# A change to a kernel

A Trainium2 kernel in raw Bass. Each change is traced through the code before it is run; then its result is given, and at the end why.

## The inputs

From the reference program:

~~~python
D_MODEL = 1024
BATCH = 1
SEQ = 256
DEPTH = 2
CHUNK = 64
D_MIX = D_MODEL
GM_WIDTH = D_MIX // 2
GM_HEADS = 8
GM_HEAD_DIM = GM_WIDTH // GM_HEADS
GM_BLOCK = 128
SB_WIDTH = D_MIX - GM_WIDTH
SB_HEADS = 8
SB_HEAD_DIM = SB_WIDTH // SB_HEADS
SB_BLOCK = 128
IN_COLS = 2 * GM_WIDTH + 3 * SB_WIDTH
PEER_HEADS = 8
PEER_QUERY_DIM = 256
PEER_HALF = PEER_QUERY_DIM // 2
N_KEYS = 128
N_EXPERTS = N_KEYS * N_KEYS
PEER_TOPK = 16
PEER_BLOCK = 128
ADA_SCALE = 0.5
EPS = 1e-6
N_EVEN = (DEPTH + 1) // 2
N_ODD = DEPTH // 2
D_FF = 2816
FFN_RES = 0.5
NORM_EPS = 1e-6
POOL_WINDOWS = (2, 4, 8, 16)
N_POOL_GROUPS = 4
POOL_WIDTH = D_MODEL // 2
POOL_GROUP = POOL_WIDTH // N_POOL_GROUPS
CONV_WIDTH = D_MODEL // 2
CONV_KERNEL = 31
AB_IN = POOL_WIDTH + 2 * CONV_WIDTH
AB_OUT = POOL_WIDTH + CONV_WIDTH
N_HEADS = 16
HEAD_DIM = 64
ATTN_WIDTH = N_HEADS * HEAD_DIM
N_IDX_HEADS = 8
IDX_DIM = 64
TOPK_MAX = 256
Q_BLOCK = 128
C_IN = sum(C_SPLITS)
REL_BUCKETS = 32
REL_MAX_DIST = 128
def setup_inputs(seed=0):
    out = dict(first_inputs(seed))
    for name, value in second_inputs(seed + 1).items():
        if name != "x":
            out[name + "_2"] = value
    for name, value in third_inputs(seed + 2).items():
        if name != "x":
            out[name + "_3"] = value
    return out
def setup_inputs(seed=0):
    import zlib
    import numpy as np
    out = dict(_drawn_inputs(seed))
    spreads = {}
    factors = {'d_skip_3': 2.758}
    for name, (base, spread) in spreads.items():
        noise = np.random.default_rng([zlib.crc32(name.encode()), seed]).standard_normal(out[name].shape)
        drawn = base * np.exp(spread * noise) if base else spread * noise
        out[name] = __import__('jax').numpy.asarray(drawn.astype(out[name].dtype))
    for name, factor in factors.items():
        out[name] = (out[name] * factor).astype(out[name].dtype)
    return out
~~~

## The kernel

This version passes the check below. Parts that the changes do not touch are left out, as marked.

~~~python
from collections import namedtuple
from contextlib import ExitStack, contextmanager
import math
import numpy as np
import concourse.bass as bass
from concourse import mybir
ALU = mybir.AluOpType
ACT = mybir.ActivationFunctionType
AX = mybir.AxisListType
F32 = mybir.dt.float32
F32R = mybir.dt.float32r
I32 = mybir.dt.int32
U32 = mybir.dt.uint32
P = 128
D = 1024
KT = D // P
SEQ = 256
NB = SEQ // P
# ... lines 19 to 24 left out
FF_STEPS = DFF // FF_COLS
EPS = 1e-6
# ... lines 27 to 30 left out
TOPK = 16
# ... lines 32 to 35 left out
PAIR = 2
URING = 10
VRING = 10
NDIAG = 14
# ... lines 40 to 49 left out
def shape_constants():
    i = np.arange(P)
    eye = np.eye(P)
    before = i[:, None] < i[None, :]
    upto = i[:, None] <= i[None, :]
    strict3 = np.concatenate([before, np.ones((P, P)), before], 1)
    count = np.minimum(np.arange(SEQ)[None] + 1, np.array([2, 4, 8, 16])[:, None])
# ... lines 57 to 93 left out
class Program:
# ... lines 95 to 102 left out
    def place(self):
        nc = self.nc
        consts, where = shape_constants()
        self.X = self.sb("X", [P, NB, D])
        self.hT = self.sb("hT", [P, KT, SEQ])
        self.ring = self.sb("ring", [P, RING, SLOT])
        self.cst = self.sb("cst", [P, consts.shape[1]])
        def table(name):
            lo, hi = where[name]
# ... lines 112 to 115 left out
        self.after = table("after")
# ... lines 117 to 122 left out
        self.neghalf = table("neghalf")
# ... lines 124 to 126 left out
        self.ms = self.sb("ms", [P, NB])
        self.rstd = self.sb("rstd", [P, NB])
        self.mu = self.sb("mu", [P, NB])
        self.negmu = self.sb("negmu", [P, NB])
        self.xn = self.sb("xn", [P, NB, D])
# ... lines 132 to 134 left out
        self.modA = self.sb("modA", [P, 2, KT])
        self.gate = self.sb("gate", [P, 2, D])
        self.PS = self.ctx.enter_context(nc.psum_tensor("PS", [P, 8, BANK], F32))
        self.banks = [[nc.alloc_semaphore(f"stage{b}_{i}") for i in range(24)] for b in range(2)]
        self.w_landed = [nc.alloc_semaphore(f"w_landed{i}") for i in range(RING)]
        self.w_used = nc.alloc_semaphore("w_used")
# ... lines 141 to 143 left out
        self.v_landed = [nc.alloc_semaphore(f"v_landed{i}") for i in range(VRING)]
# ... lines 145 to 154 left out
    def plan(self):
# ... lines 156 to 186 left out
        for l in range(2):
            stages.append((f"ffn1_{l}", ffn(a["ffn1_w_gate_2"][l], a["ffn1_w_up_2"][l], a["ffn1_w_down_2"][l])))
            if l == 0:
                stages += [("ab_in", lin(a["ab_w_in_2"][0], full(1536))),
                           ("ab_out", lin(a["ab_w_out_2"][0], full(D)))]
            else:
                stages += [("c_in", lin(a["c_w_in_2"][0], [(3072, 512), [(3584, 64), (3584, 64), (3648, 8)]] + full(3072))),
                           ("c_out", lin(a["c_w_out_2"][0], full(D)))]
            stages.append((f"ffn2_{l}", ffn(a["ffn2_w_gate_2"][l], a["ffn2_w_up_2"][l], a["ffn2_w_down_2"][l])))
        w3 = a["w_in_3"]
        stages += [("ffn1_3", ffn(a["ffn1_w_gate_3"], a["ffn1_w_up_3"], a["ffn1_w_down_3"])),
                   ("ssm_in", lin(w3, [(6144, 32)] + [(2048 + c, 512) for c in range(0, 4096, 512)])),
                   ("ssm_z", lin(w3, full(2048) + [(6176, 512), (6688, 512)])),
                   ("ssm_out", lin(a["w_ssm_out_3"], full(D))),
                   ("att_in", lin(w3, [(7200 + c, 512) for c in range(0, 2048, 512)])),
                   ("att_out", lin(a["w_att_out_3"], full(D)) + lin(w3, [(9248 + c, 512) for c in range(0, 2048, 512)])),
                   ("mix3_out", lin(a["w_o_3"], full(D))),
                   ("ffn2_3", ffn(a["ffn2_w_gate_3"], a["ffn2_w_up_3"], a["ffn2_w_down_3"]))]
        self.chunks, self.chunk_end = [], {}
        for name, chunks in stages:
            self.chunks += chunks
            self.chunk_end[name] = len(self.chunks)
        self.landed_at, total = [], [0] * RING
        for n, chunk in enumerate(self.chunks):
# ... lines 211 to 217 stand in the diff
        side_first, first = self.side_issued, self.issued
# ... lines 219 to 224 stand in the diff
            kind, what = self.chunks[n]
            if kind == "lin":
                for at, w, width, src in what:
                    dst = slot[:, 0:4 * width].rearrange("p (k n) -> p k n", k=4)[:, :, at:at + w]
                    sp.dma_start(dst, src).then_inc(self.w_landed[n % RING], 16)
            else:
                dst = slot.rearrange("p (k n) -> p k n", k=2)
                sp.dma_start(dst, what).then_inc(self.w_landed[n % RING], 16)
        self.load_side(sp, side_last)
        self.issued = max(first, last)
# ... lines 235 to 238 left out
    def load_side(self, sp, upto):
        for n in range(self.side_issued, upto):
            if n >= SIDE_RING:
                sp.wait_ge(self.side_used, n - SIDE_RING + 1)
            l, g, k, h = self.side_chunks[n]
            c = (SIDE_GROUP * g + h) * SIDE_COLS
            sp.dma_start(self.side_ring[:, n % SIDE_RING, :],
                         self.a["ada_w"][l, k * P:(k + 1) * P, c:c + SIDE_COLS]).then_inc(self.side_landed[n % SIDE_RING], 16)
        self.side_issued = max(self.side_issued, upto)
    def sum_side(self, ve, count):
# ... lines 249 to 258 left out
        self.side_taken += count
# ... lines 260 to 269 left out
    def place_side(self, ctx, count):
        self.side_ring = self.sb("ada_ring", [P, SIDE_RING, SIDE_COLS], ctx=ctx)
        self.side_acc = self.sb("ada_sums", [P, 6, D], ctx=ctx)
        self.side_end += count
    def take(self, pe):
        n = self.taken
        self.taken += 1
# ... lines 277 to 283 stand in the diff
        self.base = self.taken
        names = names.split()
        assert len(names) <= len(mine)
        with nc.Block(no_gpsimd_drain=True) as block:
            @block.gpsimd
            def _(pool):
                nc.gpsimd.sem_clear(range(other[0].num, other[-1].num + 1))
# ... lines 291 to 297 stand in the diff
        for b in range(NB):
            nc.vector.tensor_tensor_reduce(self.xn[:, b, :], self.X[:, b, :], self.X[:, b, :], 1.0 / D, EPS,
                                           ALU.mult, ALU.add, self.ms[:, b:b + 1])
        nc.vector.drain().then_inc(S.n_ms, 1)
        ve.wait_ge(S.n_rstd, 1)
        for b in range(NB):
            nc.vector.tensor_scalar(self.xn[:, b, :], self.X[:, b, :], self.rstd[:, b:b + 1], None,
                                    ALU.mult).then_inc(S.n_xn, 1)
        if between:
            between()
        self.evacuate_tiles(ve, nc.vector, S, 1, scale, shift)
    def norm_gpsimd(self, pool, S):
        pool.wait_ge(S.n_ms, 1)
        self.nc.gpsimd.tensor_tensor(self.rstd[:], self.ms[:], self.neghalf[:, 0:NB], ALU.pow).then_inc(S.n_rstd, 1)
    def norm_tensor(self, pe, S, src=None):
        nc = self.nc
        for b in range(NB):
            pe.wait_ge(S.n_xn, b + 1)
            for g in range(2):
                for j in range(4):
                    k = 4 * g + j
# ... lines 319 to 325 stand in the diff
                for j in range(4):
                    k = 4 * g + j
                    out = self.hT[:, k, b * P:(b + 1) * P]
                    src = self.PS[:, 4 + 2 * b + g, j * P:(j + 1) * P]
                    bias = shift[:, k:k + 1] if shift is not None else 0.0
                    if odd:
                        if shift is None:
                            ins = ops.tensor_scalar(out, src, scale[:, k:k + 1], None, ALU.mult)
                        else:
                            ins = ops.tensor_scalar(out, src, scale[:, k:k + 1], bias, ALU.mult, ALU.add)
                    elif shift is None:
# ... lines 337 to 343 stand in the diff
    def project(self, pe, S, jobs, actT, kts, first=0):
        nc = self.nc
        for j, (kind, w) in enumerate(jobs, first):
            pair = 2 * (j % 2)
            if j >= 2:
                pe.wait_ge((S.p_free0, S.p_free1)[j % 2], 2 * (j // 2))
            for g in range(kts // 4):
# ... lines 351 to 364 left out
                ins.then_inc(self.w_used, 1)
    def leave(self, eng, j, per=2):
        eng.wait_ge(self.w_used, self.base + (j + 1) * per)
# ... lines 368 to 371 left out
    def load_constants(self):
        nc, a = self.nc, self.a
        with ExitStack() as ctx, self.stage("rows turned turned_out") as (block, S):
# ... lines 375 to 386 left out
            def _(sp):
                sp.wait_ge(loads, 16 * len(dmas))
# ... lines 389 to 427 left out
    def ffn(self, name, gain=None, layer_norm=None):
        nc = self.nc
        with ExitStack() as ctx, self.stage(
# ... lines 431 to 444 left out
            last = 3 * FF_STEPS - 1
# ... lines 446 to 448 left out
            def count(n, i, per):
# ... lines 450 to 457 left out
            def up(pe, c, i, parity, half, head=False):
                pe.wait_ge(S.w_lo, count(c + 1, i, 3 * WINDOWS))
                parts = [x.rearrange("p (k n) -> p k n", k=4) for x in halves(c)]
                order = [(kk, b) for b in range(NB) for kk in range(4)] if head else [(kk, b) for kk in range(4) for b in range(NB)]
                for kk, b in order:
                    k, tok = 4 * half + kk, slice(b * P, (b + 1) * P)
                    if head and kk == 0:
                        pe.wait_ge(S.hT_split, 2 * half + b + 1)
                    ins = product(self.PS[:, 2 * parity + b, :], [hT_hi[:, k, tok], hT_lo[:, k, tok]],
                                  [x[:, kk, :] for x in parts], k == 0, k == KT - 1)
                ins.then_inc(self.w_used, 1)
            def turn(pe, s, i, parity):
                pe.wait_ge(S.hid_ready, count(s + 1, i, WINDOWS))
# ... lines 471 to 475 left out
            def down(pe, s, c, i, first=False):
                pe.wait_ge(S.w_lo, count(c + 1, i, 3 * WINDOWS))
                pe.wait_ge(S.hid_lo, count(s + 1, i, WINDOWS))
# ... lines 479 to 488 left out
                ins.then_inc(self.w_used, 1)
            @block.tensor
            def _(pe):
# ... lines 492 to 497 left out
                for g in range(2):
                    for b in range(NB):
# ... lines 500 to 503 left out
                        ins.then_inc(S.n_tr, 1)
# ... lines 505 to 516 left out
            def _(act):
                def hi(c, i=None):
                    act.wait_ge(self.w_landed[(base + c) % RING], landed(c, i))
                    if c >= SPLIT:
                        act.wait_ge(self.w_used, count(base + c - SPLIT + 1, i, 3 * WINDOWS))
                    nc.scalar.copy(halves(c)[0], self.ring[:, (base + c) % RING, :]).then_inc(S.w_hi, 1)
                def silu_step(s, i, used):
                    act.wait_ge(self.w_used, count(base + used, i, 3 * WINDOWS))
# ... lines 525 to 527 left out
                    else:
                        if s == 0:
                            act.wait_ge(S.n_rstd, 1)
# ... lines 531 to 533 left out
                def hid_hi(s, i):
                    act.wait_ge(S.hid_turned, count(s + 1, i, WINDOWS))
                    nc.scalar.copy(hidT_hi[:].rearrange("p t n -> p (t n)"), self.PS[:, 2 * (s % 2), :]).then_inc(S.hid_hi, 1)
# ... lines 537 to 548 left out
                for g in range(2):
                    for b in range(NB):
                        act.wait_ge(S.n_tr, 2 * g + b + 1)
# ... lines 552 to 573 left out
            def _(ve):
                def lo(c, i=None):
                    ve.wait_ge(S.w_hi, count(c + 1, i, 3 * WINDOWS))
                    slot = self.ring[:, (base + c) % RING, :]
                    nc.vector.tensor_tensor(halves(c)[1], slot, halves(c)[0], ALU.subtract).then_inc(S.w_lo, 1)
                def window(s, i):
                    ve.wait_ge(S.silu_done, count(s + 1, i, WINDOWS))
# ... lines 581 to 591 left out
                    ve.wait_ge(S.hid_hi, count(s + 1, i, WINDOWS))
# ... lines 593 to 718 left out
    def mixer(self, l):
        nc, a = self.nc, self.a
        with ExitStack() as ctx:
            U = self.sb("gelu_u", [P, NB, HALF], ctx=ctx)
            V = self.sb("gelu_v", [P, NB, HALF], ctx=ctx)
            QT = self.sb("stick_qT", [P, 4, SEQ], ctx=ctx)
# ... lines 725 to 729 left out
            side = nc.alloc_semaphore(f"mixer_side{l}")
            group = KT * SIDE_GROUP
            bias = self.col("ada_b")[:, 6 * KT * l:]
            with self.stage("n_ms n_rstd n_xn n_tr n_hT p_free0 p_free1", f"mix_in{l}", side=2 * group) as (block, S):
# ... lines 734 to 754 left out
                def _(ve):
# ... lines 756 to 761 left out
                    for j, dst, scale in ((2, QT, 0.125), (3, KT_, 1.0)):
                        count = left * 5 // 8 if j == 2 else left // 2
# ... lines 764 to 773 left out
            with ExitStack() as inner, self.stage("scores sp keep summed expo att pv wT wT_out v_ms v_rstd v_hat gated gated_out gate_sum gate_out ada_sum",
                            side=0 if l == 0 else None) as (block, S):
# ... lines 776 to 780 left out
                AHEAD = 4
                z_banks = (0, 1, 6, 7)
                ab = self.sb("stick_abs", [P, AHEAD, W3], ctx=inner)
                sp = self.sb("stick_softplus", [P, AHEAD, W3], ctx=inner)
# ... lines 785 to 789 left out
                def _(pe):
                    def scores(h):
                        r, t, Z = 64 * (h % 2), h // 2, self.PS[:, z_banks[h % AHEAD], :]
                        if h >= AHEAD:
                            pe.wait_ge(S.expo, h - AHEAD + 1)
                        nc.tensor.matmul(Z[:, 0:SEQ], KT_[r:r + 64, t, 0:P], QT[r:r + 64, t, :], start=True, stop=False,
                                         skip_group_check=True)
                        nc.tensor.matmul(Z[:, SEQ:W3], KT_[r:r + 64, t, P:SEQ], QT[r:r + 64, t, P:SEQ], start=False,
                                         stop=False, skip_group_check=True).then_inc(S.scores, 1)
# ... lines 799 to 814 left out
                    pe.wait_ge(side, 64)
# ... lines 816 to 843 left out
                def _(act):
                    def log_keep(h):
                        i = h % AHEAD
                        act.wait_ge(S.scores, h + 1)
# ... lines 848 to 851 left out
                        nc.scalar.activation(sp[:, i, :], sp[:, i, :], ACT.Ln, bias=1.0).then_inc(S.sp, 1)
                    def weights(h):
# ... lines 854 to 865 left out
                def _(ve):
                    def keeps(h):
                        i = h % AHEAD
                        ve.wait_ge(S.sp, h + 1)
# ... lines 870 to 879 left out
                    def gate_inputs():
# ... lines 881 to 884 left out
                        nc.vector.tensor_scalar(vms[:], vms[:], 1.0 / 64, EPS, ALU.mult, ALU.add).then_inc(S.v_ms, 1)
# ... lines 886 to 909 left out
                    for h in range(HEADS):
                        if h == 1:
                            ve.wait_ge(side, 64)
# ... lines 913 to 930 left out
                def _(pool):
                    pool.wait_ge(S.v_ms, 1)
                    nc.gpsimd.tensor_tensor(vrs[:], vms[:], self.neghalf[:, 0:NB * HEADS], ALU.pow).then_inc(S.v_rstd, 1)
            with self.stage("n_ms n_rstd n_xn n_tr n_hT p_free0 p_free1 summed columns", f"mix_out{l}",
                            side=group if l == 0 else None) as (block, S):
# ... lines 936 to 940 left out
                def _(pe):
                    self.norm_tensor(pe, S, src=Y)
                    pe.wait_ge(S.n_hT, self.N_HT)
# ... lines 944 to 949 left out
                def _(act):
                    act.wait_ge(S.n_xn, 1)
# ... lines 952 to 956 left out
                def _(ve):
# ... lines 958 to 962 left out
                    nc.vector.drain().then_inc(S.n_ms, 1)
                    ve.wait_ge(S.n_rstd, 1)
                    for i in range(4):
                        ins = nc.vector.tensor_scalar(halves[:, i, :], halves[:, i, :], rs4[:, i:i + 1], None, ALU.mult)
                        if i % 2:
                            ins.then_inc(S.n_xn, 1)
# ... lines 969 to 974 left out
                def _(pool):
                    pool.wait_ge(S.n_ms, 1)
                    nc.gpsimd.tensor_tensor(rs4[:], ms4[:], self.neghalf[:, 0:4], ALU.pow).then_inc(S.n_rstd, 1)
# ... lines 978 to 994 left out
    def peer(self, l):
        nc, a = self.nc, self.a
        with ExitStack() as ctx:
            N2 = 2 * HEADS
            keys = self.sb("peer_keys", [P, 2, P], ctx=ctx)
            keysT = self.sb("peer_keysT", [P, 2, P], ctx=ctx)
# ... lines 1001 to 1003 left out
            side = nc.alloc_semaphore(f"peer_side{l}")
# ... lines 1005 to 1019 left out
            shifted = self.sb("gate_shifted", [P, PAIR, TOPK], ctx=ctx)
# ... lines 1021 to 1024 left out
                start.append(len(item_of))
                item_of += [p] * (TOPK * heads)
            slots = len(item_of)
            def column(n):
                p = item_of[n]
# ... lines 1030 to 1035 stand in the diff
                for half in range(2):
                    c = slice(8 * half, 8 * half + 8)
                    for i in range(n):
                        nc.vector.max(values[:, i, c], src[:, i, :])
                    nc.vector.drain()
# ... lines 1041 to 1045 left out
                    if half == 0:
# ... lines 1047 to 1061 left out
            def pairs(ve, S, p):
# ... lines 1063 to 1066 left out
                if p > 0:
                    ve.wait_ge(S.expd, p)
                nc.vector.tensor_tensor(shifted[:, r], ts[:, r], ts[:, r, 0:1].to_broadcast([P, heads, TOPK]),
                                        ALU.subtract).then_inc(S.shifted, 1)
# ... lines 1071 to 1077 left out
                for s in range(2):
# ... lines 1079 to 1085 left out
                    nc.vector.tensor_reduce(found[:, s, r], pick[:, r], AX.X, ALU.add)
# ... lines 1087 to 1092 left out
                nc.vector.tensor_scalar(E[:, b, columns(p)], idf[:, i], float(l * P * P), None, ALU.add).then_inc(S.ids, 1)
            def gates(ve, S, p):
                b, h, heads = work[p]
                ve.wait_ge(S.expd, p + 1)
                g = G[:, b, columns(p)].rearrange("p (h k) -> p h k", h=heads)
                r = slice(0, heads)
                nc.vector.tensor_reduce(sums[:, r], g, AX.X, ALU.add)
# ... lines 1100 to 1102 left out
                nc.vector.tensor_tensor(g, g, rsum[:, r].unsqueeze(2).to_broadcast([P, heads, TOPK]), ALU.mult)
                nc.vector.drain()
            def exponentials(act, S, p):
                b, h, heads = work[p]
                act.wait_ge(S.shifted, p + 1)
# ... lines 1108 to 1115 stand in the diff
                acc = QT[:, 0].rearrange("p t n -> p (t n)")
                rest = QT[:, 1].rearrange("p t n -> p (t n)")
                spare = self.xn[:].rearrange("p b d -> p (b d)")
                dots, wts = spare[:, 0:P], spare[:, P:2 * P]
                diag = spare[:, 2 * P:].rearrange("p (d n) -> p d n", n=P)
                shift = self.mod[:, 3 * KT:4 * KT]
# ... lines 1122 to 1135 stand in the diff
                                                       start=True, stop=True)
                            ins.then_inc(S.scores, 1)
                    def back(b):
                        for k in range(KT):
                            ins = nc.tensor.transpose(H[b][:, k * P:(k + 1) * P], self.hT[:, k, b * P:(b + 1) * P], self.ident)
                        ins.then_inc(S.back, 1)
                    self.norm_tensor(pe, S)
                    pe.wait_ge(side, 32)
# ... lines 1144 to 1169 stand in the diff
                    back(1)
                    pe.wait_ge(S.p_free0, 4)
                    pe.wait_ge(S.p_free1, 4)
                    for r, n in enumerate(summed):
                        b, m = work[item_of[n]][0], l * slots + n
                        if r % 2 == 0:
                            pe.wait_ge(S.diag, r // 2 + 1)
                        pe.wait_ge(*slot_landed(self.v_landed, VRING, m))
                        for h in range(2):
                            ins = nc.tensor.matmul(self.PS[:, 2 * b + h, :], diag[:, r % NDIAG, :],
                                                   rowsV[:, m % VRING, h * BANK:(h + 1) * BANK],
                                                   start=(n % (slots // NB) == 0),
                                                   stop=(n == slots // NB - 1 or n == summed[-1]), skip_group_check=True)
                        if r % 2 == 1 or r == len(summed) - 1:
                            ins.then_inc(self.v_used, 1)
                @block.scalar
# ... lines 1186 to 1204 stand in the diff
                    collect(0, 2, 4, 2)
                    exponentials(act, S, 0)
                    for j in range(1, parts):
                        self.leave(act, j)
                        if j >= 2:
                            act.wait_ge(S.scores, 2 * j)
                        for e in range(2):
                            queries(j, e)
                        nc.scalar.drain().then_inc(S.queries, 1)
                        collect(j, 0, LISTS, 2 * j + 2)
                        if j == 2:
                            exponentials(act, S, 1)
                    for p, (b, h, heads) in enumerate(work):
                        c = columns(p)
                        act.wait_ge(S.dots, p + 1)
                        nc.scalar.activation(wts[:, c], dots[:, c], ACT.Gelu_apprx_tanh).then_inc(S.gelu, 1)
                        act.wait_ge(S.weights, p + 1)
                        for n in range(start[p], start[p] + TOPK * heads):
                            if n not in tail:
# ... lines 1224 to 1226 left out
                                ins = nc.scalar.activation(diag[:, r % NDIAG, :], self.ident, ACT.Copy,
                                                           scale=wts[:, column(n):column(n) + 1])
                                if r % 2 == 1 or r == len(summed) - 1:
                                    ins.then_inc(S.diag, 1)
# ... lines 1231 to 1233 left out
                def _(ve):
                    def weigh(p):
                        c = columns(p)
                        ve.wait_ge(S.gelu, p + 1)
                        nc.vector.tensor_tensor(wts[:, c], wts[:, c], G[:, work[p][0], c], ALU.mult)
                        nc.vector.drain().then_inc(S.weights, 1)
                    def products(p, ahead):
                        b, h, heads = work[p]
                        size = TOPK * heads
                        for i in range(size):
                            n = start[p] + i
                            m, e = l * slots + n, column(n)
                            ve.wait_ge(*slot_landed(self.u_landed, URING, m))
# ... lines 1247 to 1256 left out
                        nc.vector.drain().then_inc(S.dots, 1)
                    def choose(p):
                        b, h, heads = work[p]
                        ve.wait_ge(S.score_out, collected(b, h + heads - 1))
                        yield from lists(p)
                        yield from pairs(ve, S, p)
                    def residual(b):
                        sums = self.PS[:, 2 * b:2 * b + 2, :]
                        pair = acc.rearrange("p (h n) -> p h n", h=2)
                        ve.wait_ge(self.v_used, used + -(-sum(n < (b + 1) * slots // NB for n in summed) // 2))
                        if b == 1:
                            nc.vector.tensor_tensor(rest.rearrange("p (h n) -> p h n", h=2), sums,
                                                    rest.rearrange("p (h n) -> p h n", h=2), ALU.add)
                            nc.vector.drain()
                            nc.vector.tensor_tensor(acc, rest, self.gate[:, 1, :], ALU.mult)
                        else:
                            nc.vector.tensor_tensor(pair, sums, self.gate[:, 1, :].rearrange("p (h n) -> p h n", h=2), ALU.mult)
# ... lines 1274 to 1280 stand in the diff
                        pass
                    for p, (b, h, heads) in enumerate(work):
                        if h == 0:
                            ve.wait_ge(S.back, b + 1)
# ... lines 1285 to 1288 left out
                    for i, n in enumerate(tail):
                        m, e = l * slots + n, column(n)
                        ve.wait_ge(*slot_landed(self.v_landed, VRING, m))
                        row = rowsV[:, m % VRING, :]
# ... lines 1293 to 1296 left out
                        ins.then_inc(S.tail, 1)
# ... lines 1298 to 1300 left out
                def _(pool):
                    def gather(n, table, rows, ring, landed):
                        m = l * slots + n
                        pool.indirect_dma_start(rows[:, m % ring, :], None, a[table].rearrange("l n d -> (l n) d"),
                                                bass.IndirectOffsetOnAxis(ap=E[:, work[item_of[n]][0], column(n):column(n) + 1], axis=0)
                                                ).then_inc(landed[m % ring], 16)
                    def gather_u(n):
                        m = l * slots + n
                        if n == start[item_of[n]]:
                            pool.wait_ge(S.ids, item_of[n] + 1)
# ... lines 1311 to 1314 left out
                    def gather_v(n):
                        before = [i for i in (n - VRING, n + 1 - VRING) if i >= 0]
                        if any(i in summed for i in before):
                            pool.wait_ge(self.v_used, used + summed.index(max(i for i in before if i in summed)) // 2 + 1)
                        if any(i in tail for i in before):
# ... lines 1320 to 1326 stand in the diff
                        if n + 2 >= start[item_of[v]] + TOPK * work[item_of[v]][2] + VLAG:
                            gather_v(v)
                            v += 2
                    for v in range(v, slots, 2):
                        gather_v(v)
    def pool_conv(self):
        nc, a = self.nc, self.a
        PAD = KERN - 1
        with ExitStack() as ctx:
# ... lines 1336 to 1341 left out
            side = nc.alloc_semaphore("pool_w_landed")
            gain = self.col("mix_norm_2")[:, 0:KT]
            with self.stage("n_ms n_rstd n_xn n_tr n_hT p_free0 p_free1 sig", "ab_in") as (block, S):
                @block.tensor
                def _(pe):
                    self.norm_tensor(pe, S)
                    pe.wait_ge(S.n_hT, self.N_HT)
                    self.project(pe, S, [("F", 512)] * 3, self.hT, KT)
                @block.scalar
                def _(act):
                    act.dma_start(pw[:], a["pool_w_2"][0].rearrange("g c d -> c g d")).then_inc(side, 16)
# ... lines 1353 to 1373 left out
            with self.stage("diag conv_pe pool_in pool_mm pool_out mean_mm centred var_mm c_var c_rstd c_diag c_spread zn conv_out sq") as (block, S):
# ... lines 1375 to 1379 left out
                NDIAG = 8
                diag = self.sb("tap_diag", [P, NDIAG, P], ctx=ctx)
# ... lines 1382 to 1386 left out
                def _(act):
                    n = 0
                    for c in (2, 3):
                        for j in range(KERN):
                            if n >= NDIAG:
                                act.wait_ge(S.conv_pe, n - NDIAG + 1)
                            nc.scalar.activation(diag[:, n % NDIAG, :], self.ident, ACT.Copy, scale=taps[:, j, c:c + 1]).then_inc(S.diag, 1)
# ... lines 1394 to 1401 left out
                def _(pe):
                    n = 0
                    for c in (2, 3):
                        for j in range(KERN):
                            pe.wait_ge(S.diag, n + 1)
# ... lines 1407 to 1409 left out
                        if c == 2:
                            pe.wait_ge(side, 16)
# ... lines 1412 to 1431 left out
                def _(ve):
# ... lines 1433 to 1458 left out
                    scale = self.col("pool_scale_2")
# ... lines 1460 to 1469 left out
                    nc.vector.tensor_scalar(self.ms[:], self.PS[:, 5, 0:NB], 1.0 / HALF, EPS, ALU.mult, ALU.add).then_inc(S.c_var, 1)
# ... lines 1471 to 1477 left out
                def _(pool):
                    pool.wait_ge(S.c_var, 1)
                    nc.gpsimd.tensor_tensor(self.rstd[:], self.ms[:], self.neghalf[:, 0:NB], ALU.pow).then_inc(S.c_rstd, 1)
# ... lines 1481 to 1489 left out
    def attention(self, block, S, ctx, heads, dh, QT, KT_, V, mask, bias, YT):
        nc = self.nc
        W3 = 3 * P
        AHEAD = 4
# ... lines 1494 to 1503 left out
        def _(pe):
            def scores(h):
                L, r, t = self.PS[:, logit_banks[h % AHEAD], :], rows(h), h // per
                if h >= AHEAD:
                    pe.wait_ge(S.a_masked, h - AHEAD + 1)
                nc.tensor.matmul(L[:, 0:P], QT[r, t, 0:P], KT_[r, t, 0:P], start=True, stop=(bias is None), skip_group_check=True)
                ins = nc.tensor.matmul(L[:, P:W3], QT[r, t, P:SEQ], KT_[r, t, :], start=False, stop=(bias is None), skip_group_check=True)
                if bias is not None:
                    nc.tensor.matmul(L[:, 0:P], self.anti, bias[:, h, P:SEQ], start=False, stop=True, skip_group_check=True)
                    ins = nc.tensor.matmul(L[:, P:W3], self.anti, bias[:, h, :], start=False, stop=True, skip_group_check=True)
                ins.then_inc(S.a_scores, 1)
# ... lines 1515 to 1591 left out
    def sparse_attention(self):
# ... lines 1593 to 1595 left out
        with ExitStack() as ctx:
            QT = self.sb("dsa_qT", [P, KT, SEQ], ctx=ctx)
# ... lines 1598 to 1607 left out
            side = nc.alloc_semaphore("dsa_side")
            gain = self.col("mix_norm_2")[:, KT:2 * KT]
            with self.stage("n_ms n_rstd n_xn n_tr n_hT p_free0 p_free1 rb rb_out index relu used", "c_in") as (block, S):
# ... lines 1611 to 1614 left out
                def _(pe):
# ... lines 1616 to 1621 left out
                    for g in range(2):
                        slot = self.take(pe)[:, 0:4 * 136].rearrange("p (k n) -> p k n", k=4)
                        for kk in range(4):
                            k = 4 * g + kk
                            st, sp = k == 0, k == KT - 1
# ... lines 1627 to 1734 left out
    def hybrid(self):
        nc = self.nc
        with ExitStack() as ctx:
            YS = self.sb("ssm_branch", [P, NB, D], ctx=ctx)
            QT = self.sb("moba_qT", [P, KT, SEQ], ctx=ctx)
# ... lines 1740 to 1743 left out
    def mamba(self, ctx, YS, QT):
        nc, a = self.nc, self.a
        XS = self.sb("ssm_x", [P, NB, SSM_D], ctx=ctx)
        with ExitStack() as scan:
# ... lines 1748 to 1751 left out
            side = nc.alloc_semaphore("ssm_rows_landed")
# ... lines 1753 to 1861 left out
            with ExitStack() as inner, self.stage(
# ... lines 1863 to 1882 left out
                def _(pe):
                    nc.tensor.matmul(self.PS[:, 6, 0:SSM_H], self.after, DA[:, 0, :], start=True, stop=True)
                    nc.tensor.matmul(self.PS[:, 6, SSM_H:2 * SSM_H], self.upto, DA[:, 1, :], start=True, stop=True).then_inc(S.cums, 1)
                    def first(n):
# ... lines 1887 to 1952 left out
                def _(ve):
# ... lines 1954 to 1956 left out
                    def weights(n):
# ... lines 1958 to 1963 left out
                    def collect(n):
                        c, g = work[n]
                        ve.wait_ge(S.y, n + 1)
                        out = XS[:, c, g * W:(g + 1) * W]
                        Yb = self.PS[:, 4 + n % 2, :]
                        if c == 1:
                            h4 = ecum[:, 1, SSM_R * g:SSM_R * (g + 1)].unsqueeze(2).to_broadcast([P, SSM_R, SSM_P])
                            nc.vector.tensor_tensor(heads(inter[:]), heads(Yb[:, W:2 * W]), h4, ALU.mult)
                        nc.vector.tensor_tensor(out, out, Yb[:, 0:W], ALU.add).then_inc(S.y_out, 1)
                        if c == 1:
                            nc.vector.drain()
                            nc.vector.tensor_tensor(out, out, inter[:], ALU.add)
                            nc.vector.drain()
# ... lines 1977 to 2058 left out
    def moba(self, ctx, YS, QT):
# ... lines 2060 to 2067 left out
        side = nc.alloc_semaphore("moba_side")
# ... lines 2069 to 2189 left out
~~~

## The check

Each version is built for the chip and then run in the instruction-level simulator with its race detector on. The run must end, and the outputs must be finite and agree with the reference within bounds. A version can fail by a data race, a semaphore race, a deadlock, NaN or inf, wrong values, a read of memory that it has not written, or a refusal by the build. The simulator fills memory that was never written with NaN and refuses most reads of bytes that still belong to an earlier tile.

## Change 1, to the kernel above

~~~diff
--- before.py
+++ after.py
@@ -211,7 +211,7 @@
             total[n % RING] += 16 * (len(chunk[1]) if chunk[0] == "lin" else 1)
             self.landed_at.append(total[n % RING])
         self.issued = self.taken = 0
-    def load_weights(self, sp, name, side=None):
+    def load_weights(self, sp, name, side=None, hold=None):
         end = self.chunk_end.get(name, self.taken)
         last = min(len(self.chunks), end + RING)
         side_last = min(self.side_end, self.side_taken + side + SIDE_RING) if side is not None else self.side_issued
@@ -219,6 +219,8 @@
         for n in range(first, last):
             due = side_last if name == "ahead" else side_first + -(-(side_last - side_first) * 3 * (n - first + 1) // (2 * (last - first)))
             self.load_side(sp, min(due, side_last))
+            if hold and n == end:
+                sp.wait_ge(*hold)
             if n >= RING:
                 sp.wait_ge(self.w_used, n - RING + 1)
             slot = self.ring[:, n % RING, :]
@@ -277,7 +279,7 @@
         pe.wait_ge(self.w_landed[n % RING], self.landed_at[n])
         return self.ring[:, n % RING, :]
     @contextmanager
-    def stage(self, names, weights=None, side=None):
+    def stage(self, names, weights=None, side=None, hold=None):
         nc = self.nc
         mine, other = self.banks[self.n_stage % 2], self.banks[(self.n_stage + 1) % 2]
         self.n_stage += 1
@@ -291,7 +293,7 @@
             if weights or side is not None:
                 @block.sync
                 def _(sp):
-                    self.load_weights(sp, weights, side)
+                    self.load_weights(sp, weights, side, hold)
             yield block, namedtuple("StageSemaphores", names)(*mine[:len(names)])
     def norm_vector(self, ve, S, scale, shift, between=None):
         nc = self.nc
@@ -319,7 +321,7 @@
                     ins = nc.tensor.transpose(self.PS[:, 4 + 2 * b + g, j * P:(j + 1) * P],
                                               (src or self.xn)[:, b, k * P:(k + 1) * P], self.ident)
                 ins.then_inc(S.n_tr, 1)
-    def evacuate_tiles(self, eng, ops, S, odd, scale, shift):
+    def evacuate_tiles(self, eng, ops, S, odd, scale, shift, first=None):
         for b in range(NB):
             for g in (odd,):
                 eng.wait_ge(S.n_tr, 2 * b + g + 1)
@@ -337,7 +339,7 @@
                         ins = ops.activation(out, src, ACT.Copy, scale=scale[:, k:k + 1])
                     else:
                         ins = ops.activation(out, src, ACT.Identity, bias=bias, scale=scale[:, k:k + 1])
-                ins.then_inc(S.n_hT, 1)
+                ins.then_inc(first if first is not None and b == 0 else S.n_hT, 1)
     def norm_scalar(self, act, S, scale, shift):
         self.evacuate_tiles(act, self.nc.scalar, S, 0, scale, shift)
     N_HT = 4
@@ -1030,6 +1032,8 @@
                 return TOPK * work[p][1] + n - start[p]
             def columns(p):
                 return slice(TOPK * work[p][1], TOPK * (work[p][1] + work[p][2]))
+            def slot_landed(sem, ring, m):
+                return sem[m % ring], 16 * (m // ring + 1)
             tail = [n for n in range(slots - TAIL, slots) if n % 3 == 2]
             summed = [n for n in range(slots) if n not in tail]
             def top16(values, indices, src, n):
@@ -1108,8 +1112,9 @@
                 nc.scalar.activation(G[:, b, columns(p)], shifted[:, 0:heads].rearrange("p h k -> p (h k)"),
                                      ACT.Exp).then_inc(S.expd, 1)
             with self.stage(
-                    "n_ms n_rstd n_xn n_tr n_hT p_free0 p_free1 back keysT keysT_out half scores score_out "
-                    "queries shifted expd ids dots gelu weights diag tail", f"peer_q{l}") as (block, S):
+                    "n_ms n_rstd n_xn n_tr n_hT0 n_hT p_free0 p_free1 back keysT keysT_out half scores score_out "
+                    "queries shifted expd ids dots gelu weights diag tail", f"peer_q{l}",
+                    hold=slot_landed(self.v_landed, VRING, (l + 1) * slots - 4)) as (block, S):
                 QT = self.sb("peer_qT", [P, 2, LISTS, SEQ], ctx=ctx)
                 rowsU = self.sb("u_rows", [P, URING, D], ctx=ctx)
                 rowsV = self.sb("v_rows", [P, VRING, D], ctx=ctx)
@@ -1122,14 +1127,12 @@
                 parts = HEADS // PAIR
                 H = [self.PS[:, 6:8, :].rearrange("p h n -> p (h n)"), self.PS[:, 4:6, :].rearrange("p h n -> p (h n)")]
                 used = l * -(-len(summed) // 2)
-                def slot_landed(sem, ring, m):
-                    return sem[m % ring], 16 * (m // ring + 1)
                 def collected(b, h):
                     return b + 1 + (2 * h if h < 2 else 2 * (h // 2) + 2)
                 @block.tensor
                 def _(pe):
-                    def scores(j, first, last):
-                        for b in range(NB):
+                    def scores(j, first, last, blocks=range(NB)):
+                        for b in blocks:
                             for i in range(first, last):
                                 ins = nc.tensor.matmul(self.PS[:, 4 + b, i * P:(i + 1) * P],
                                                        QT[:, j % 2, i, b * P:(b + 1) * P], keysT[:, i % 2, :],
@@ -1144,26 +1147,31 @@
                     for i in range(2):
                         ins = nc.tensor.transpose(self.PS[:, 3, i * P:(i + 1) * P], keys[:, i, :], self.ident)
                     ins.then_inc(S.keysT, 1)
-                    pe.wait_ge(S.n_hT, self.N_HT)
                     wq = [self.take(pe).rearrange("p (k n) -> p k n", k=4) for _ in range(2)]
-                    for e in range(2):
+                    def half(e, lo, hi):
                         for k in range(KT):
                             for t in range(2):
                                 c = (2 * e + t) * P
-                                ins = nc.tensor.matmul(self.PS[:, e, t * SEQ:(t + 1) * SEQ], wq[k // 4][:, k % 4, c:c + P],
-                                                       self.hT[:, k, :], start=(k == 0 and t == 0), stop=(k == KT - 1),
+                                ins = nc.tensor.matmul(self.PS[:, e, t * SEQ + lo:t * SEQ + hi], wq[k // 4][:, k % 4, c:c + P],
+                                                       self.hT[:, k, lo:hi], start=(k == 0 and t == 0 and lo == 0), stop=(k == KT - 1),
                                                        skip_group_check=True)
-                        if e == 0:
-                            ins.then_inc(S.half, 1)
-                            back(0)
-                            pe.wait_ge(S.keysT_out, 1)
-                        else:
-                            ins.then_inc(self.w_used, 2)
-                        pe.wait_ge(S.queries, e + 1)
-                        scores(0, 2 * e, 2 * e + 2)
+                        return ins
+                    pe.wait_ge(S.n_hT0, 2)
+                    half(0, 0, P).then_inc(S.half, 1)
+                    pe.wait_ge(S.keysT_out, 1)
+                    pe.wait_ge(S.queries, 1)
+                    scores(0, 0, 2, [0])
+                    pe.wait_ge(S.n_hT, 2)
+                    half(0, P, SEQ).then_inc(S.half, 1)
+                    back(0)
+                    half(1, 0, SEQ).then_inc(self.w_used, 2)
+                    pe.wait_ge(S.queries, 2)
+                    scores(0, 0, 2, [1])
+                    pe.wait_ge(S.queries, 3)
+                    scores(0, 2, 4)
                     for j in range(1, parts):
                         self.project(pe, S, [("F", 512)], self.hT, KT, first=j)
-                        pe.wait_ge(S.queries, j + 2)
+                        pe.wait_ge(S.queries, j + 3)
                         pe.wait_ge(S.score_out, 2 * j + 2)
                         scores(j, 0, LISTS)
                     pe.wait_ge(S.score_out, 2 * parts + 2)
@@ -1186,19 +1194,23 @@
                 def _(act):
                     for i, name in enumerate(("peer_k1", "peer_k2")):
                         act.dma_start(keys[:, i, :], a[name][l]).then_inc(side, 16)
-                    self.norm_scalar(act, S, self.modA[:, 1, :], shift)
+                    self.evacuate_tiles(act, nc.scalar, S, 0, self.modA[:, 1, :], shift, S.n_hT0)
                     def queries(j, e):
                         nc.scalar.copy(QT[:, j % 2, 2 * e:2 * e + 2, :].rearrange("p t n -> p (t n)"),
                                        self.bank(j, e)).then_inc(self.freed(S, j), 1)
-                    def collect(j, first, last, count):
-                        for b in range(NB):
+                    def collect(j, first, last, count, blocks=range(NB)):
+                        for b in blocks:
                             act.wait_ge(S.scores, count + b + 1)
                             nc.scalar.copy(SC[:, b, LISTS * j + first:LISTS * j + last].rearrange("p i n -> p (i n)"),
                                            self.PS[:, 4 + b, first * P:last * P]).then_inc(S.score_out, 1)
-                    act.wait_ge(S.half, 1)
-                    queries(0, 0)
-                    nc.scalar.drain().then_inc(S.queries, 1)
-                    collect(0, 0, 2, 0)
+                    for b in range(NB):
+                        act.wait_ge(S.half, b + 1)
+                        ins = nc.scalar.copy(QT[:, 0, 0:2, b * P:(b + 1) * P],
+                                             self.PS[:, 0, :].rearrange("p (t n) -> p t n", t=2)[:, :, b * P:(b + 1) * P])
+                        if b == 1:
+                            ins.then_inc(S.p_free0, 1)
+                        nc.scalar.drain().then_inc(S.queries, 1)
+                        collect(0, 0, 2, 0, [b])
                     self.leave(act, 0)
                     queries(0, 1)
                     nc.scalar.drain().then_inc(S.queries, 1)
@@ -1274,7 +1286,15 @@
                         nc.vector.drain()
                         nc.vector.tensor_tensor(self.X[:, b, :], self.X[:, b, :], acc, ALU.add)
                         nc.vector.drain()
-                    self.norm_vector(ve, S, self.modA[:, 1, :], shift)
+                    for b in range(NB):
+                        nc.vector.tensor_tensor_reduce(self.xn[:, b, :], self.X[:, b, :], self.X[:, b, :], 1.0 / D, EPS,
+                                                       ALU.mult, ALU.add, self.ms[:, b:b + 1])
+                        nc.vector.drain().then_inc(S.n_ms, 1)
+                    for b in range(NB):
+                        ve.wait_ge(S.n_rstd, b + 1)
+                        nc.vector.tensor_scalar(self.xn[:, b, :], self.X[:, b, :], self.rstd[:, b:b + 1], None,
+                                                ALU.mult).then_inc(S.n_xn, 1)
+                    self.evacuate_tiles(ve, nc.vector, S, 1, self.modA[:, 1, :], shift, S.n_hT0)
                     ve.wait_ge(S.keysT, 1)
                     nc.vector.tensor_copy(keysT[:].rearrange("p i n -> p (i n)"), self.PS[:, 3, 0:2 * P]).then_inc(S.keysT_out, 1)
                     for _ in choose(0):
@@ -1320,7 +1340,9 @@
                             pool.wait_ge(S.tail, 1 + tail.index(max(i for i in before if i in tail)))
                         for i in range(2):
                             gather(n + i, "peer_v", rowsV, VRING, self.v_landed)
-                    self.norm_gpsimd(pool, S)
+                    for b in range(NB):
+                        pool.wait_ge(S.n_ms, b + 1)
+                        nc.gpsimd.tensor_tensor(self.rstd[:, b:b + 1], self.ms[:, b:b + 1], self.neghalf[:, b:b + 1], ALU.pow).then_inc(S.n_rstd, 1)
                     v = 0
                     for n in range(0, slots, 2):
                         gather_u(n)
~~~

### Trace

1. Hunks in order.
 - `load_weights`: new `hold`; at `n == end`, SP waits on it.
 - `stage`: passes `hold` to `load_weights`.
 - `evacuate_tiles`: new `first`; block 0's increment goes to that semaphore.
 - `slot_landed`: moved above the stage.
 - Stage names: `n_hT0` added; `hold` is the landing of V slot `(l + 1) * slots - 4`.
 - PE: `scores` takes `blocks`; the first projection is split by token block in bank 0; banks 1, 4, 5, 6, 7 are used in a new order; later `queries` waits become `j + 3`.
 - ACT: evacuation with `n_hT0`; two half copies into `QT`, two collects.
 - DVE and Pool: norm statistics, `n_ms` and `n_rstd` per block.

2. Does the name list still fit? n_ms to p_free1 is 8, back to score_out brings 14, queries to tail brings 23. The bank holds `range(24)`, and `assert len(names) <= len(mine)` holds. All names used (`S.n_hT0`, `S.half`, `S.n_hT`) are present.

3. Is `slot_landed` usable in the `with` header? It needs `slots`, set by `slots = len(item_of)` above, and `self.v_landed`, made in `place`. The definition now stands before the header.

4. Can the hold hang SP? The stage's own chunks have n < end, so they are issued first. From n = end on, SP waits for V slot `slots - 4`. `start=(n % (slots // NB) == 0)` and TOPK·HEADS·NB suggest slots = 256, so m = 252 for l = 0: semaphore index 2, value 16·26 = 416. That gather is issued by Pool in this stage's final loop, and depends on E, `v_used` and `tail`, which need only chunks below end. No cycle. If `issued` already passed end, the wait is simply never emitted; RING is left out, but both cases are harmless.

5. Can different increments meet that wait? Index 2 receives m = 2, 12, ..., 252, which is 26 gathers of 16. 416 needs all of them. The next gather there is m = 262, in the other layer's stage, after this block. With the ring of 10, no further gather on that index follows in this stage. For l = 1, m = 508, index 8, value 16·51, likewise.

6. Norm chain. DVE writes `ms[:, 0:1]`, drains, n_ms = 1; then block 1, n_ms = 2. Pool waits `b + 1`, writes `rstd[:, b:b + 1]`, n_rstd = b + 1; DVE waits `b + 1`. Pool may read ms column 0 while DVE writes column 1: different bytes. The scale overwrites `xn`, which the reduce had used as output; both drains precede it. Pool operands are SBUF columns of one element, which is legal.

7. Evacuation. n_tr is waited as 1, 3 on ACT (banks 4, 6) and 2, 4 on DVE (banks 5, 7). Block 0 gives n_hT0 one increment from each engine, total 2; block 1 gives n_hT total 2. PE waits `n_hT0, 2` and `n_hT, 2`, so each wait needs both engines. Any remaining wait for `N_HT` = 4 in this stage would hang; the printed one is removed, and the printed DVE and ACT code has none.

8. Split accumulation in bank 0. `half(0, 0, P)`: k = 0, t = 0, lo = 0 sets start, writing columns 0:128. The Trainium skill's PSUM page says this clears the bits of the whole 2 KiB bank over the written quadrants, not the data. t = 1 writes 256:384 with bits clear, so overwrites; k = 1..7 accumulate. `half(0, P, SEQ)` never sets start: at k = 0 columns 128:256 and 384:512 still have clear bits, as only written columns get them, so they are overwritten, then accumulated to k = 7. Could a start have been needed there? No; it would only have cleared bits of finished columns. `half(1, 0, SEQ)` has lo = 0 and starts bank 1 normally.

9. Bank 0 collisions. ACT waits half ≥ 1, copies block 0 columns, drains, queries = 1. PE waits `S.queries, 1` before writing bank 0 again. ACT's block 1 copy waits half ≥ 2; PE is then in banks 6, 7 and 1. The next write to bank 0 is `project` at j = 2, waiting p_free0 ≥ 2: one from the block 1 copy, one from `queries(0, 1)`. The count is kept.

10. Copy shapes: `QT[:, 0, 0:2, 0:128]` is [128, 2, 128]; the source view of 512 columns as (2, 256), sliced, is the same. Scores read `QT[:, 0, i, b*P:(b+1)*P]` for i in 0, 1, the part just copied.

11. Scores for block 0 write bank 4, last read by ACT's block 0 evacuation: ordered by n_hT0 = 2. Block 1 scores write bank 5, read by DVE before n_hT0 = 2. `keysT_out` ≥ 1 precedes the first use of keysT, and also bank 3's reuse by `project` at j = 1. `back(0)` writes banks 6 and 7, evacuated by ACT and DVE before n_hT = 2.

12. `scores(0, 2, 4)` writes banks 4 and 5 again after queries ≥ 3. ACT order is copy b0, queries 1, collect bank 4, copy b1, queries 2, collect bank 5, leave, copy e = 1, drain, queries 3. The drain follows both collects, so there is no same-bank clash.

13. Counts. scores: 1, 2, then 4, then 2 per j; collect waits 1, 2, then 3, 4. score_out follows the same order, so `collected` stays valid. queries is 3 after j = 0 and j + 3 after each j: j = 1 waits 4, j = 3 waits 6. Before QT[:, 0] is rewritten at j = 2, ACT waits scores ≥ 4, all of j = 0.

14. Deadlock? PE waits queries 1, from ACT, which first evacuates block 1; all transposes already precede on PE. ACT's collect b0 needs scores 1, issued right after. Then half 2 needs n_hT 2, free of ACT's later work. Collect b1 needs scores 2, which needs queries 2, already raised. `leave` needs w_used + 2, raised by `half(1, ...)` earlier on PE. The chain closes without a cycle.

15. xn reuse as dots, wts and diag starts after `S.back`, which on PE is behind the transposes of xn; the later `back(0)` only delays it.

16. Nothing found fails. The riskiest access is PE's second write pass in bank 0 without start; it rests on `start=(k == 0 and t == 0 and lo == 0)` having cleared the whole bank and on `pe.wait_ge(S.queries, 1)`. The forecast is a pass; residual risk lies in left-out lines.

Verdict before the run: it passes the check (chance of passing: 91 in 100).

### Result

The version passed the check. It also gave the right result on a Trainium2 chip.

## Why change 1 passed

A near version failed with a data race:

~~~text
PsumBankConflict: PSUM bank conflict (core 0): PE WRITE(PS) and the earlier Activation READ(PS) both use PSUM bank 6, partitions 0-31, and nothing orders them: the earlier instruction is Activation instruction #91 and engine PE is only synchronized with Activation instructions through #87.
Prior Instruction I-2316 : ACT Activation out=[dt.float32@hT_set+896:[[2048, 128], [1, 128]]] in=[dt.float32@PS_set+3456:[[4096, 128], [1, 128]], dt.float32@mod_set+27:[[48, 128], [1, 1]], dt.float32@modA_set+11:[[16, 128], [1, 1]], 0] func=ActivationFunctionType.Identity  update:S[stage1_5]++1
[cut]
~~~

From that version to this one:

~~~diff
--- before.py
+++ after.py
@@ -1159,5 +1159,4 @@
                     pe.wait_ge(S.n_hT0, 2)
                     half(0, 0, P).then_inc(S.half, 1)
-                    back(0)
                     pe.wait_ge(S.keysT_out, 1)
                     pe.wait_ge(S.queries, 1)
@@ -1165,4 +1164,5 @@
                     pe.wait_ge(S.n_hT, 2)
                     half(0, P, SEQ).then_inc(S.half, 1)
+                    back(0)
                     half(1, 0, SEQ).then_inc(self.w_used, 2)
                     pe.wait_ge(S.queries, 2)
~~~

The easiest break is where `back(0)` stands on PE. Its target `H[0]` is `self.PS[:, 6:8, :]`, banks 6 and 7. The normalisation transposes put block 1 in those same banks (`4 + 2 * b + g`), and ACT empties bank 6 while DVE empties bank 7.

After the split, `pe.wait_ge(S.n_hT0, 2)` counts only block 0's evacuations, from banks 4 and 5. Banks 6 and 7 are covered by `pe.wait_ge(S.n_hT, 2)`, one increment from each engine.

The near version ran `back(0)` before that wait. Its message names ACT #91, which reads `PS_set+3456` (6·512 + 384, bank 6), writes `hT_set+896` (k = 3, block 1) and increments `stage1_5`. Index 5 in the name list is `n_hT`. PE was synchronized only through #87, four activations earlier: by the code, the end of block 0's group. Between the `n_hT0` and `n_hT` waits of the near version only `back(0)` writes bank 6 on PE, so the PE write is one of its transposes; the part of the message shown prints no PE instruction.

The passing version moves that one line below the `n_hT` wait. The rule comes from the message, and the Trainium skill's PSUM page agrees: a TensorE write and a ScalarE read of one bank and quadrant must be ordered. The near version on a chip: not run.

The trace in hindsight. Step 11 decided it: `back(0)` writes banks 6 and 7, "evacuated by ACT and DVE before n_hT = 2". That is exactly the order the near version lacked. Step 16 instead called bank 0's second write pass the riskiest access; the runs show a failure at bank 6.

The recounts hold: 23 names in 24 semaphores, 26·16 = 416 on index 2, `queries` at 3 after j = 0 and j + 3 afterwards.

Step 4 rested on inferred `slots` = 256 and an unprinted RING. Step 9's second `p_free0` increment rested on `freed`, whose body is left out. The pass, in the simulator and on the chip, agrees with bank 0's accumulation without a second start and with the hold on SP not hanging.

To carry over. When one completion semaphore is split by token block, list for each PE write behind it which block's evacuation last reads that PSUM bank. Then check that the write follows that block's wait, even where its input needs only the other block.
